# A change to a kernel

A Trainium2 kernel in Tile for eight cores. Each change is traced through the code before it is run; then its result is given, and at the end why.

## The inputs

From the reference program:

~~~python
D_MODEL = 1024
BATCH = 1
SEQ = 512
DEPTH = 1
N_MIXERS = 2
MEM_LEN = 256
D_FF = 2752
LN_EPS = 1e-5
ALPHA = (2 * DEPTH) ** 0.25
BETA_INIT = (8 * DEPTH) ** -0.25
GDN_HEADS = 6
GDN_DK = 128
GDN_DV = 128
GDN_W = GDN_HEADS * GDN_DV
GDN_CONV = 4
GDN_CHUNK = 64
DSA_HEADS = 12
DSA_DH = 64
DSA_W = DSA_HEADS * DSA_DH
DSA_KV_RANK = 256
IDX_HEADS = 8
IDX_DIM = 64
TOPK_MAX = 256
Q_BLOCK = 128
MEM_HEADS = 4
MEM_DH = 64
MEM_W = MEM_HEADS * MEM_DH
GDN_IN = 4 * GDN_W + 2 * GDN_HEADS + MEM_W
DSA_IN = DSA_W + DSA_KV_RANK + IDX_HEADS * IDX_DIM + IDX_DIM + IDX_HEADS + MEM_W
MIX_OUT = GDN_W + MEM_W
kernel_name = "hybrid_gdn_dsa_macaron_deepnorm"
~~~

The reference program's inputs, by name, type and shape, before any split over the cores:

~~~text
x: bfloat16 [1, 512, 1024]
mem: bfloat16 [1, 256, 1024]
l0_ffn1_w_in: bfloat16 [1024, 5504]
l0_ffn1_w_out: bfloat16 [2752, 1024]
l0_ln1_g: bfloat16 [1024]
l0_ln1_b: bfloat16 [1024]
l0_w_in: bfloat16 [1024, 3340]
l0_conv_w: bfloat16 [4, 2304]
l0_a_log: bfloat16 [6]
l0_dt_bias: bfloat16 [6]
l0_onorm_g: bfloat16 [128]
l0_w_mem_kv: bfloat16 [1024, 512]
l0_w_o: bfloat16 [1024, 1024]
l0_ln2_g: bfloat16 [1024]
l0_ln2_b: bfloat16 [1024]
l0_ffn2_w_in: bfloat16 [1024, 5504]
l0_ffn2_w_out: bfloat16 [2752, 1024]
l0_ln3_g: bfloat16 [1024]
l0_ln3_b: bfloat16 [1024]
l1_ffn1_w_in: bfloat16 [1024, 5504]
l1_ffn1_w_out: bfloat16 [2752, 1024]
l1_ln1_g: bfloat16 [1024]
l1_ln1_b: bfloat16 [1024]
l1_w_in: bfloat16 [1024, 1864]
l1_kv_norm_g: bfloat16 [256]
l1_w_uk: bfloat16 [12, 64, 256]
l1_w_uv: bfloat16 [12, 256, 64]
l1_kidx_ln_g: bfloat16 [64]
l1_kidx_ln_b: bfloat16 [64]
l1_w_mem_kv: bfloat16 [1024, 512]
l1_w_o: bfloat16 [1024, 1024]
l1_ln2_g: bfloat16 [1024]
l1_ln2_b: bfloat16 [1024]
l1_ffn2_w_in: bfloat16 [1024, 5504]
l1_ffn2_w_out: bfloat16 [2752, 1024]
l1_ln3_g: bfloat16 [1024]
l1_ln3_b: bfloat16 [1024]
~~~

## The kernel

This version passes the check below. Parts that the changes do not touch are left out, as marked.

~~~python
import numpy as np
import ml_dtypes
from concourse import mybir, bass
ALPHA = 2.0 ** 0.25
G = [list(range(8))]
F32 = mybir.dt.float32
BF = mybir.dt.bfloat16
ACT = mybir.ActivationFunctionType
OP = mybir.AluOpType
AX = mybir.AxisListType
ET_ = mybir.EngineType
ALL = ("core_a", "core_b", "hbm")
FF = 344
KTS = [(0, 128), (128, 128), (256, 88)]
NLVL = 7
KORD = [(b, h) for b in range(4) for h in range(2)]
# ... lines 17 to 21 left out
def _consts():
    p = np.arange(128)
    ident = np.eye(128, dtype=np.float32)
    mask = (p[:, None] <= p[None, :]).astype(np.float32)
    lm = []
    for lv in range(NLVL):
        b = 1 << lv
        j, i = p[:, None], p[None, :]
        lm.append(((j // (2 * b) == i // (2 * b)) & ((j // b) % 2 == 0) & ((i // b) % 2 == 1)).astype(np.float32))
    sel = np.zeros((128, 4, 64), np.float32)
    for c in range(4):
        for r in range(8):
            for t in range(16):
                sel[r * 16 + t, c, c * 16 + t] = 0.5
# ... lines 36 to 43 stand in the diff
    pid = nc.partition_id()
    head = pid % 6
    cb_np, cf_np = _consts()
# ... lines 47 to 58 stand in the diff
        nc.sync.dma_start(out=cb[:, 0:128], in_=cb_d[:, 0:128])
        x_d = ins["x"][0]
        xs = [sp.tile([128, 1024], BF, name=f"xs{c}", tag=f"xs{c}") for c in range(4)]
        xv = x_d.rearrange("(s c t) d -> c s t d", s=8, c=4)
        for c in range(4):
            nc.sync.dma_start(out=xs[c][:], in_=xv[c])
        def load_wi(name, split):
            w = wp.tile([128, 8, 2 * FF], BF, name=name)
# ... lines 67 to 72 left out
        def load_wo(name):
            w = wp.tile([128, 3, 1024], BF, name=name)
# ... lines 75 to 82 left out
        nc.sync.dma_start(out=cb[:, 128:], in_=cb_d[:, 128:])
        cf = wp.tile([128, cf_np.shape[1]], F32, name="cf")
        nc.sync.dma_start(out=cf[:], in_=cf_d[:, :])
        idb = cb[:, 0:128]
        mask01 = cb[:, 128:256]
        lmask = [cb[:, 256 + 128 * l:384 + 128 * l] for l in range(NLVL)]
# ... lines 89 to 99 stand in the diff
        nc.gpsimd.memset(epsq[:], 4e-6 * 128e-5)
# ... lines 101 to 108 stand in the diff
                d = ins[f"l0_ln{i}_{nm}"]
                for h in range(2):
                    nc.sync.dma_start(out=g[h * 64:(h + 1) * 64, j, :], in_=d[h * 512:(h + 1) * 512].unsqueeze(0).to_broadcast([64, 512]))
            return g
        lnr_s = sp.tile([32, 128], BF, name="lnr_s")
        for i, nm in enumerate(("ln1_g", "ln1_b", "ln2_g", "ln2_b")):
            nc.sync.dma_start(out=lnr_s[i * 8:(i + 1) * 8, :], in_=ins["l0_" + nm].rearrange("(k p) -> k p", p=128))
        mem_s = sp.tile([128, 2, 1024], BF, name="mem_s")
        nc.sync.dma_start(out=mem_s[:], in_=ins["mem"][0].rearrange("(c p) d -> p c d", p=128))
        wkv = wp.tile([128, 8, 512], BF, name="wkv")
        nc.sync.dma_start(out=wkv[:], in_=ins["l0_w_mem_kv"].rearrange("(k p) f -> p k f", p=128))
        win = ins["l0_w_in"].rearrange("(k p) f -> p k f", p=128)
        wba = wp.tile([128, 8, 12], BF, name="wba")
        nc.sync.dma_start(out=wba[:], in_=win[:, :, 3072:3084])
        gp_b = sp.tile([128, 2, 6], BF, name="gp_b")
        nc.sync.dma_start(out=gp_b[:, 0, :], in_=ins["l0_a_log"][:].unsqueeze(0).to_broadcast([128, 6]))
        nc.sync.dma_start(out=gp_b[:, 1, :], in_=ins["l0_dt_bias"][:].unsqueeze(0).to_broadcast([128, 6]))
        wqm = wp.tile([128, 8, 256], BF, name="wqm")
        nc.sync.dma_start(out=wqm[:], in_=win[:, :, 3084:3340])
        wg = wp.tile([128, 4, 8, 128], BF, name="wg")
        for m in (1, 0, 2, 3):
            nc.sync.dma_start(out=wg[:, m, :, :], in_=win[:, :, bass.ds(head * 128 + 768 * m, 128)])
        ln1 = load_ln(1)
        ong_b = sp.tile([128, 1], BF, name="ong_b")
        nc.sync.dma_start(out=ong_b[:], in_=ins["l0_onorm_g"][:].unsqueeze(1))
        xT = sp.tile([128, 8, 512], BF, name="xT")
        for k in range(8):
            t = B((128, 512), BF, "xtp")
            for c in range(4):
                nc.tensor.transpose(out=t[:, c * 128:(c + 1) * 128], in_=xs[c][:, k * 128:(k + 1) * 128], identity=idb)
            if k % 2 == 0:
                nc.vector.tensor_copy(xT[:, k, :], t[:])
            else:
                nc.scalar.copy(xT[:, k, :], t[:])
        def ffn_up(rhs, wi, nm):
            hT = sp.tile([128, 3, 512], BF, name=f"hT{nm}", tag="hT")
            ps = [[A(name="g"), A(name="u")] for _ in KTS]
            def m1(m, j, i):
                o, n = KTS[m]
                k, r = rhs[i]
                mm(ps[m][j][0:n, :], lhsT=wi[:, k, j * FF + o:j * FF + o + n], rhs=r, start=(i == 0), stop=(i == 7))
# ... lines 150 to 153 left out
            for m in range(3):
# ... lines 155 to 158 left out
                sg = sp.tile([128, 512], BF, name=f"sg{nm}{m}", tag=f"sg{m}")
                last = nc.scalar.activation(sg[0:n, :], ps[m][0][0:n, :], ACT.Silu)
                nc.vector.tensor_tensor(out=hT[0:n, m, :], in0=sg[0:n, :], in1=ps[m][1][0:n, :], op=OP.mult)
            return hT
        def ffn_down(hT, wo, nm, fill):
            ysend = [sp.tile([128, 4, 512], BF, name=f"ysend{nm}{j}", tag=f"ysend{j}") for j in range(2)]
            yrecv = [sp.tile([128, 4, 512], BF, name=f"yrecv{nm}{j}", tag=f"yrecv{j}") for j in range(2)]
            with tc.collective(replica_groups=G, shared_outs=[y[:] for y in yrecv], sems=2) as cc:
                incs = []
                for j in range(2):
                    for c in range(4):
                        y = A(name="y")
                        for kt, (o, n) in enumerate(KTS):
                            mm(y[:].rearrange("p (h f) -> p h f", h=2), lhsT=hT[0:n, kt, c * 128:(c + 1) * 128],
                               rhs=wo[0:n, kt, :].rearrange("p (h j f) -> p h j f", h=2, j=2)[:, :, j, :], start=(kt == 0), stop=(kt == 2))
                        if c % 2 == 0:
                            nc.vector.tensor_copy(ysend[j][:, c, :], y[:])
                        else:
                            nc.scalar.copy(ysend[j][:, c, :], y[:])
                    incs.append(cc.remote_dma_broadcast_einops(
                        yrecv[j][:].rearrange("p c f -> p (c f)"), ysend[j][:].rearrange("p c f -> p (c f)"),
                        remote_sem=cc.sems[j], rearrange="R (S t) f -> S (R t) f", sizes={"t": 16}))
# ... lines 181 to 219 stand in the diff
                    b = i * 2 + b2
                    nc.tensor.transpose(out=tp[:, b2, :, :].rearrange("p h t -> p (h t)"), in_=zn[:, b * 128:(b + 1) * 128], identity=idb)
                for b2 in range(2):
                    k0, k1 = i * 2 + b2, 4 + i * 2 + b2
                    nc.vector.tensor_scalar(out=snd[i][:, b2, 0, :], in0=tp[:, b2, 0, :], scalar1=gT[:, 0, k0:k0 + 1], scalar2=gT[:, 1, k0:k0 + 1], op0=OP.mult, op1=OP.add)
                    nc.scalar.activation(snd[i][:, b2, 1, :], tp[:, b2, 1, :], ACT.Identity, bias=gT[:, 1, k1:k1 + 1], scale=gT[:, 0, k1:k1 + 1])
            return snd, rcv
        def ln_center(z, s, ln, nm):
            t = sp.tile([128, 512], F32, name=f"lt{nm}", tag="lt")
            for j in range(2):
                sl = slice(j * 256, (j + 1) * 256)
                nc.vector.scalar_tensor_tensor(out=t[:, sl], in0=z[j][:], scalar=s[:, 0:1], in1=ln[:, 0, sl], op0=OP.subtract, op1=OP.mult)
            return t
# ... lines 233 to 235 left out
        cwp = B((128, 12), BF, "cwp")
        nc.tensor.transpose(out=cwp[:], in_=cw_s[:], identity=idb[0:12, 0:12])
        cw = sp.tile([128, 12], F32, name="cw")
        nc.vector.tensor_copy(cw[:], cwp[:])
        diag = wp.tile([128, 12, 128], BF, name="diag")
        for i in range(12):
            nc.gpsimd.tensor_scalar(out=diag[:, i, :], in0=idb, scalar1=cw[:, i:i + 1], scalar2=None, op0=OP.mult)
        qz = sp.tile([128, 2, 128], BF, name="qz")
        nc.gpsimd.memset(qz[:], 0.0)
        raw = [sp.tile([128, 515], BF, name=f"raw{m}") for m in range(3)]
        for m in range(3):
            nc.gpsimd.memset(raw[m][:, 0:3], 0.0)
        yr1 = ffn_down(hT1, wo1, 1, None)
        nc.scalar.preload_act_table_set("natural_log_exp_and_others")
        lnp = B((128, 32), BF, "lnp")
        nc.tensor.transpose(out=lnp[:], in_=lnr_s[:], identity=idb[0:32, 0:32])
        lnT = sp.tile([128, 4, 8], F32, name="lnT")
        nc.vector.tensor_copy(lnT[:], lnp[:].rearrange("p (a k) -> p a k", a=4))
        negA = sp.tile([128, 6], F32, name="negA")
        nc.scalar.activation(negA[:], gp_b[:, 0, :], ACT.Exp)
# ... lines 256 to 262 stand in the diff
            for kk in range(2):
                for c in range(2):
                    nc.tensor.transpose(out=t[:, kk, c, :], in_=mem_s[:, c, (k2 * 2 + kk) * 128:(k2 * 2 + kk + 1) * 128], identity=idb)
            if k2 % 2 == 0:
                nc.scalar.copy(memT[:, k2 * 2:k2 * 2 + 2, :], t[:].rearrange("p a c t -> p a (c t)"))
            else:
# ... lines 269 to 286 stand in the diff
            incs = [bcast(cc, i, rcv1[i][:], snd1[i][:].rearrange("p a h t -> p (a h t)")) for i in range(2)]
            pba = B((128, 2, 6), F32, "pba")
            for i, (b, h) in enumerate(KORD):
                for d in range(2):
                    mm(pba[d * 64:(d + 1) * 64, :, :].rearrange("p a s -> p (a s)"), lhsT=snd1[b // 2][:, b % 2, h, :], rhs=wba[:, h * 4 + b, :], start=(i == 0), stop=(i == 7))
            gt = sp.tile([128, 5, 6], F32, name="gt")
            eb, zz, nz, ez, lz = [gt[:, i, :] for i in range(5)]
            nc.scalar.activation(eb, pba[:, 0, :], ACT.Exp, scale=-1.0)
            nc.vector.tensor_tensor(out=zz, in0=pba[:, 1, :], in1=dtb[:], op=OP.add)
# ... lines 296 to 341 stand in the diff
        H = lambda t, g: t[:, g * 256:(g + 1) * 256]
        C = lambda t, c: t[:, c * 128:(c + 1) * 128]
        def raw_copy(m, p, g, eng):
            o = raw[m][:, 3 + g * 256:3 + (g + 1) * 256]
            if eng == "a":
# ... lines 347 to 368 stand in the diff
        def hold(ap):
            nc.gpsimd.tensor_copy(ap, rcv1[1][0:1, 0, 0:1])
        hold(wo_t[0:1, 0, 0:1])
        nc.sync.dma_start(out=wo_t[:], in_=ins["l0_w_o"].rearrange("(k p) f -> p k f", p=128))
        hold(wi2[0:1, 0, 0:1])
        hold(wi2[0:1, 0, FF:FF + 1])
# ... lines 375 to 378 left out
        nc.sync.dma_start(out=wo2[:, 0:2, :], in_=ins["l0_ffn2_w_out"][0:256, :].rearrange("(k p) f -> p k f", p=128))
        nc.sync.dma_start(out=wo2[0:88, 2, :], in_=ins["l0_ffn2_w_out"][256:344, :])
        ln2, ln3 = load_ln(2), load_ln(3)
        pg = B((128, 8), F32, "pg")
        mm(pg[:, 0:4], lhsT=tri, rhs=graw, start=True, stop=True)
        mm(pg[:, 4:8], lhsT=ones_f, rhs=graw, start=True, stop=True)
# ... lines 385 to 455 stand in the diff
        RHS = sp.tile([128, 4, 256], BF, name="RHS")
        Kd = sp.tile([128, 4, 128], BF, name="Kd")
# ... lines 458 to 552 stand in the diff
        mm(pS[0][:], lhsT=Kd[:, 0, :], rhs=U(0), start=True, stop=True)
        S = [None]
        S.append(sp.tile([128, 128], BF, name="S1"))
        nc.scalar.copy(S[1][:], pS[0][:])
        pM = A((128, 2, 128), F32, "pM")
# ... lines 558 to 563 stand in the diff
            mm(pPT[:, c, :], lhsT=W(c), rhs=QKT[:, c, :], start=True, stop=True)
        PT = sp.tile([128, 4, 128], BF, name="PT")
        for c in (1, 2):
            mm(pS[1][:], lhsT=Kd[:, c, :], rhs=U(c), start=True, stop=False)
            mm(pS[1][:], lhsT=MT[:, c - 1, :], rhs=S[c][:], start=False, stop=True)
            S.append(sp.tile([128, 128], BF, name=f"S{c + 1}"))
            nc.scalar.copy(S[c + 1][:], pS[1][:])
# ... lines 571 to 576 stand in the diff
            mm(o, lhsT=U(c), rhs=QKT[:, c, :], start=True, stop=(c == 0))
            if c > 0:
                mm(o, lhsT=S[c][:], rhs=PT[:, c, :], start=False, stop=True)
        osq = sp.tile([128, 512], BF, name="osq")
        ob_ = sp.tile([128, 512], F32, name="ob_")
        rs2 = sp.tile([128, 512], F32, name="rs2")
        osend = sp.tile([128, 512], BF, name="osend")
        for c in range(3):
            o_mm(c)
        o_mm(3)
        pms = [A(name="pms"), A(name="pmsb")]
        for i, sl in enumerate((slice(0, 384), slice(384, 512))):
            po_ = pO[i][:].rearrange("p c t -> p (c t)")
            n = sl.stop - sl.start
            pm_ = pms[i][:, 0:n]
            nc.scalar.activation(osq[:, sl], po_, ACT.Square)
            nc.vector.tensor_tensor(out=ob_[:, sl], in0=po_, in1=Gt[:, sl], op=OP.mult)
            mm(pm_, lhsT=o1024, rhs=sqq[:, sl], start=True, stop=False)
            mm(pm_, lhsT=o128, rhs=osq[:, sl], start=False, stop=True)
# ... lines 596 to 607 stand in the diff
                for h in range(2):
                    mm(z2[j][h * 64:(h + 1) * 64, :], lhsT=l, rhs=wo_t[:, kt, h * 512 + j * 256:h * 512 + (j + 1) * 256], start=False, stop=(kt == 5))
        w_o(0, (6, 7))
# ... lines 611 to 616 stand in the diff
                cc.wait_inc(cc.sems[i], incs[i], acquire=[rcv2[i][:]])
        x2f = sp.tile([128, 512], F32, name="x2f")
        tf = ln_center(z2, s2, ln2, 2)
        nc.vector.scalar_tensor_tensor(out=x2f[:], in0=tf[:], scalar=s2[:, 4:5], in1=ln2[:, 1, :], op0=OP.mult, op1=OP.add)
        rhs2 = []
# ... lines 622 to 630 stand in the diff
        fin = [sp.tile([128, 8, 256], BF, name=f"fin{j}", tag=f"rcv{j}") for j in range(2)]
        with tc.collective(replica_groups=G, shared_outs=[f[:] for f in fin], sems=2) as cc:
            incs = []
            for j in range(2):
                sl = slice(j * 256, (j + 1) * 256)
                nc.vector.scalar_tensor_tensor(out=x3b[:, sl], in0=tf[:, sl], scalar=s3[:, 4:5], in1=ln3[:, 1, sl], op0=OP.mult, op1=OP.add)
# ... lines 637 to 643 left out
~~~

## The check

Each version is built for the chip and then run in the instruction-level simulator with its race detector on. The run must end, and the outputs must be finite and agree with the reference within bounds. A version can fail by a data race, a semaphore race, a deadlock, NaN or inf, wrong values, a read of memory that it has not written, or a refusal by the build. The simulator fills memory that was never written with NaN and refuses most reads of bytes that still belong to an earlier tile. Tile gives a tile its slot at its first write; tiles of one tag take their slots in the order in which the code first writes them, while other ready work may be reordered; a deadlock over slots is found when the kernel is built. The race detector takes semaphore waits and drains, with what follows from them, as order. Queue order serves between TensorE's matmuls and transposes, except in the row-tile case below; on another engine it does not order a compute instruction's write after an earlier compute instruction's read, whatever the distance. It also counts as data races, when nothing orders them, two engines on one PSUM bank and 32-partition quadrant, reads included; two matmuls from different row tiles of one tiling mode into one bank and quadrant; and two Pool instructions in which different Q7 cores both read or both write the same 16 partitions, the cores being counted from each operand's start partition. A wait on an engine's compute instruction covers its earlier compute instructions. Most reads of SBUF or PSUM bytes last written under another tensor's name are refused, padding included.

## Change 1, to the kernel above

~~~diff
--- before.py
+++ after.py
@@ -36,8 +36,7 @@
     cb = np.concatenate([ident, mask] + lm + [sel.reshape(128, 256), np.full((128, 128), 1 / 128), np.full((128, 128), 1 / 1024)], axis=1).astype(ml_dtypes.bfloat16)
     same = (p[:, None] % 64) == (p[None, :] % 64)
     pm = np.where(same, 0.5, 0.0)
-    pd = np.where(same, np.where(p[:, None] < 64, 0.5, -0.5), 0.0)
-    cf = np.concatenate([mask, pm, pd, ident * ALPHA, np.ones((128, 128))], axis=1).astype(np.float32)
+    cf = np.concatenate([mask, pm, np.ones((128, 128))], axis=1).astype(np.float32)
     return cb, cf
 def kernel(tc, ins, outs):
     nc = tc.nc
@@ -47,12 +46,12 @@
     cb_d = nc.inline_tensor(cb_np, name="cbf")
     cf_d = nc.inline_tensor(cf_np, name="cff")
     with tc.sbuf_pool(name="w", bufs=1) as wp, tc.sbuf_pool(name="s", bufs=1) as sp, \
-            tc.psum_pool(name="pa", bufs=6) as pa, tc.psum_pool(name="pb", bufs=2) as pb, \
+            tc.psum_pool(name="pa", bufs=8) as pa, \
             tc.manual_schedule(engines={ET_.PE, ET_.Activation, ET_.DVE}):
         def A(shape=(128, 512), dt=F32, name="a"):
             return pa.tile(list(shape), dt, name=name, tag="a")
         def B(shape=(128, 512), dt=F32, name="b"):
-            return pb.tile(list(shape), dt, name=name, tag="b")
+            return pa.tile(list(shape), dt, name=name, tag="a")
         mm = nc.tensor.matmul
         nc.scalar.preload_act_table(ACT.Silu)
         cb = wp.tile([128, cb_np.shape[1]], BF, name="cb")
@@ -89,11 +88,11 @@
         so = 256 + 128 * NLVL
         sel = [cb[:, so + c * 64: so + (c + 1) * 64] for c in range(4)]
         o128, o1024 = cb[:, so + 256:so + 384], cb[:, so + 384:so + 512]
-        tri, pmm, pdm, aId, ones_f = [cf[:, 128 * i:128 * (i + 1)] for i in range(5)]
+        tri, pmm, ones_f = [cf[:, 128 * i:128 * (i + 1)] for i in range(3)]
         onesb = wp.tile([128, 1], BF, name="onesb")
         nc.gpsimd.memset(onesb[:], 1.0)
-        mhalf = wp.tile([128, 1], F32, name="mhalf")
-        nc.gpsimd.memset(mhalf[:], -0.5)
+        eps5 = wp.tile([128, 1], F32, name="eps5")
+        nc.gpsimd.memset(eps5[:], 1e-5)
         phalf = wp.tile([128, 4], F32, name="phalf")
         nc.gpsimd.memset(phalf[:], 0.5)
         epsq = wp.tile([128, 1], F32, name="epsq")
@@ -101,8 +100,14 @@
         xres = sp.tile([128, 512], BF, name="xres")
         for h in range(2):
             nc.sync.dma_start(out=xres[h * 64:(h + 1) * 64, :], in_=x_d[bass.ds(pid * 64, 64), h * 512:(h + 1) * 512])
-        xresf = sp.tile([128, 512], F32, name="xresf")
-        nc.gpsimd.tensor_copy(xresf[:], xres[:])
+        def hilo(eng, x, nm):
+            xa = sp.tile([128, 512], F32, name=f"xa{nm}", tag="xa")
+            hl = [sp.tile([128, 512], BF, name=f"hl{nm}{i}") for i in range(2)]
+            eng.tensor_scalar(out=xa[:], in0=x, scalar1=ALPHA, scalar2=None, op0=OP.mult)
+            nc.gpsimd.tensor_copy(hl[0][:], xa[:])
+            nc.gpsimd.tensor_tensor(out=hl[1][:], in0=xa[:], in1=hl[0][:], op=OP.subtract)
+            return hl
+        hl1 = hilo(nc.gpsimd, xres[:], 1)
         def load_ln(i):
             g = wp.tile([128, 2, 512], BF, name=f"ln{i}")
             for j, nm in enumerate(("g", "b")):
@@ -181,39 +186,44 @@
                 for j in range(2):
                     cc.wait_inc(cc.sems[j], incs[j], acquire=[yrecv[j][:]])
             return yrecv
-        def residual(resf):
+        def residual(hl):
             z = [A((128, 256), name=f"z{j}") for j in range(2)]
             for j in range(2):
-                for h in range(2):
-                    mm(z[j][h * 64:(h + 1) * 64, :], lhsT=aId[:, h * 64:(h + 1) * 64], rhs=resf[:, j * 256:(j + 1) * 256], start=True, stop=False)
+                for i in range(2):
+                    for h in range(2):
+                        mm(z[j][h * 64:(h + 1) * 64, :], lhsT=idb[:, h * 64:(h + 1) * 64], rhs=hl[i][:, j * 256:(j + 1) * 256], start=(i == 0), stop=False)
             return z
         def sel_reduce(z, yrecv, j):
             for c in range(4):
                 for h in range(2):
                     mm(z[j][h * 64:(h + 1) * 64, :], lhsT=sel[c], rhs=yrecv[j][:, c, h * 256:(h + 1) * 256], start=False, stop=(c == 3))
-        def ln_stats(z, nm, between):
+        def ln_stats(z, nm, between, after=None):
             st = sp.tile([128, 2, 6], F32, name=f"st{nm}")
             for j in range(2):
                 between(j)
                 nc.vector.bn_stats(st[:, j, :], z[j][:])
             mv = sp.tile([128, 2], F32, name=f"mv{nm}")
             nc.vector.bn_aggr(mv[:], st[:])
-            pst = B((128, 4), F32, "pst")
-            mm(pst[:, 0:2], lhsT=pmm, rhs=mv[:], start=True, stop=True)
-            mm(pst[:, 2:4], lhsT=pdm, rhs=mv[:], start=True, stop=True)
+            pst = B((128, 2), F32, "pst")
+            mm(pst[:], lhsT=pmm, rhs=mv[:], start=True, stop=True)
+            if after:
+                after()
             s = sp.tile([128, 6], F32, name=f"s{nm}")
-            nc.vector.tensor_copy(s[:, 0:3], pst[:, 0:3])
-            nc.vector.scalar_tensor_tensor(out=s[:, 3:4], in0=s[:, 2:3], scalar=s[:, 2:3], in1=s[:, 1:2], op0=OP.mult, op1=OP.add)
-            nc.vector.tensor_scalar(out=s[:, 3:4], in0=s[:, 3:4], scalar1=1e-5, scalar2=None, op0=OP.add)
-            nc.gpsimd.tensor_tensor(out=s[:, 4:5], in0=s[:, 3:4], in1=mhalf[:], op=OP.pow)
+            nc.vector.tensor_tensor(out=s[:, 1:2], in0=mv[:, 0:1], in1=pst[:, 0:1], op=OP.subtract)
+            nc.vector.scalar_tensor_tensor(out=s[:, 2:3], in0=s[:, 1:2], scalar=s[:, 1:2], in1=pst[:, 1:2], op0=OP.mult, op1=OP.add)
+            nc.scalar.activation(s[:, 3:4], s[:, 2:3], ACT.Ln, bias=eps5[:])
+            nc.scalar.activation(s[:, 4:5], s[:, 3:4], ACT.Exp, scale=-0.5)
+            nc.vector.tensor_copy(s[:, 0:1], pst[:, 0:1])
             return s
-        def ln_gather(z, s, gT, nm):
+        def ln_gather(z, s, gT, nm, mid=None):
             nc.vector.scalar_tensor_tensor(out=s[:, 5:6], in0=s[:, 0:1], scalar=-1.0, in1=s[:, 4:5], op0=OP.mult, op1=OP.mult)
             zn = sp.tile([128, 512], BF, name=f"zn{nm}", tag="zn")
             nc.vector.tensor_scalar(out=zn[:, 0:256], in0=z[0][:], scalar1=s[:, 0:1], scalar2=s[:, 4:5], op0=OP.subtract, op1=OP.mult)
             nc.scalar.activation(zn[:, 256:512], z[1][:], ACT.Identity, bias=s[:, 5:6], scale=s[:, 4:5])
             snd = [sp.tile([128, 2, 2, 64], BF, name=f"snd{nm}{i}", tag=f"snd{i}") for i in range(2)]
             rcv = [sp.tile([128, 8, 256], BF, name=f"rcv{nm}{i}", tag=f"rcv{i}") for i in range(2)]
+            if mid:
+                mid()
             for i in range(2):
                 tp = B((128, 2, 2, 64), BF, "gtp")
                 for b2 in range(2):
@@ -256,7 +266,7 @@
         dtb = sp.tile([128, 6], F32, name="dtb")
         nc.vector.tensor_copy(dtb[:], gp_b[:, 1, :])
         nc.vector.tensor_scalar(out=negA[:], in0=negA[:], scalar1=-1.0, scalar2=None, op0=OP.mult)
-        z1 = residual(xresf)
+        z1 = residual(hl1)
         memT = sp.tile([128, 8, 256], BF, name="memT")
         for k2 in range(4):
             t = B((128, 2, 2, 128), BF, "mtp")
@@ -269,18 +279,17 @@
                 nc.vector.tensor_copy(memT[:, k2 * 2:k2 * 2 + 2, :], t[:].rearrange("p a c t -> p a (c t)"))
         KT = sp.tile([128, 2, 256], BF, name="KT")
         Vm = sp.tile([128, 2, 256], BF, name="Vm")
-        def mem_k():
-            pk = A((128, 2, 256), F32, "pk")
-            for m in range(2):
-                for k in range(8):
-                    mm(pk[:, m, :], lhsT=wkv[:, k, m * 128:(m + 1) * 128], rhs=memT[:, k, :], start=(k == 0), stop=(k == 7))
-            nc.scalar.mul(KT[:], pk[:], 0.125)
-        def between1(j):
-            sel_reduce(z1, yr1, j)
-            if j == 0:
-                mem_k()
-        s1 = ln_stats(z1, 1, between=between1)
-        snd1, rcv1 = ln_gather(z1, s1, lnT[:, 0:2, :], 1)
+        pk = A((128, 2, 256), F32, "pk")
+        pv = A((128, 2, 256), F32, "pv")
+        def mem_k(m):
+            for k in range(8):
+                mm(pk[:, m, :], lhsT=wkv[:, k, m * 128:(m + 1) * 128], rhs=memT[:, k, :], start=(k == 0), stop=(k == 7))
+        def mem_v(mt):
+            for k in range(8):
+                mm(pv[:, mt, :], lhsT=memT[:, k, mt * 128:(mt + 1) * 128], rhs=wkv[:, k, 256:512], start=(k == 0), stop=(k == 7))
+        s1 = ln_stats(z1, 1, lambda j: sel_reduce(z1, yr1, j), after=lambda: mem_k(0))
+        snd1, rcv1 = ln_gather(z1, s1, lnT[:, 0:2, :], 1, mid=lambda: mem_k(1))
+        nc.scalar.mul(KT[:], pk[:], 0.125)
         grc = sp.tile([128, 8, 12], F32, name="grc")
         gsn = sp.tile([128, 2, 6], F32, name="gsn")
         with tc.collective(replica_groups=G, shared_outs=[r[:] for r in rcv1] + [grc[:]], sems=3) as cc:
@@ -296,46 +305,45 @@
             nc.vector.scalar_tensor_tensor(out=nz, in0=zz, scalar=-1.0, in1=zz, op0=OP.mult, op1=OP.min)
             nc.scalar.activation(ez, nz, ACT.Exp)
             nc.scalar.activation(lz, ez, ACT.Ln, bias=1.0)
+            nc.scalar.preload_act_table(ACT.Tanh)
             nc.vector.tensor_scalar(out=eb, in0=eb, scalar1=1.0, scalar2=None, op0=OP.add)
-            nc.vector.reciprocal(gsn[:, 0, :], eb)
+            nc.vector.reciprocal(eb, eb)
+            nc.vector.tensor_scalar(out=gsn[:, 0, :], in0=eb, scalar1=-1.0, scalar2=None, op0=OP.mult)
             nc.vector.scalar_tensor_tensor(out=lz, in0=zz, scalar=0.0, in1=lz, op0=OP.max, op1=OP.add)
             nc.vector.tensor_tensor(out=gsn[:, 1, :], in0=lz, in1=negA[:], op=OP.mult)
             incs.append(bcast(cc, 2, grc[:], gsn[:].rearrange("p a s -> p (a s)")))
             for i, r in enumerate((rcv1[0], rcv1[1], grc)):
                 cc.wait_inc(cc.sems[i], incs[i], acquire=[r[:]])
-        x1f = sp.tile([128, 512], F32, name="x1f")
-        tf = ln_center(z1, s1, ln1, 1)
-        nc.vector.scalar_tensor_tensor(out=x1f[:], in0=tf[:], scalar=s1[:, 4:5], in1=ln1[:, 1, :], op0=OP.mult, op1=OP.add)
-        pv = A((128, 2, 256), F32, "pv")
-        for mt in range(2):
-            for k in range(8):
-                mm(pv[:, mt, :], lhsT=memT[:, k, mt * 128:(mt + 1) * 128], rhs=wkv[:, k, 256:512], start=(k == 0), stop=(k == 7))
-        nc.scalar.copy(Vm[:], pv[:])
         pq = B((128, 2, 64), F32, "pq")
         for m in range(2):
             for i, (b, h) in enumerate(KORD):
                 mm(pq[:, m, :], lhsT=wqm[:, h * 4 + b, m * 128:(m + 1) * 128], rhs=snd1[b // 2][:, b % 2, h, :], start=(i == 0), stop=(i == 7))
         for hh in range(2):
             nc.vector.tensor_copy(qz[hh * 64:(hh + 1) * 64, :, hh * 64:(hh + 1) * 64], pq[hh * 64:(hh + 1) * 64, :, :])
+        mem_v(0)
         psc = A((128, 2, 256), F32, "psc")
         for m in range(2):
             mm(psc[:, m, :], lhsT=qz[:, m, :], rhs=KT[:, m, :], start=True, stop=True)
+        x1f = sp.tile([128, 512], F32, name="x1f")
+        tf = ln_center(z1, s1, ln1, 1)
+        nc.vector.scalar_tensor_tensor(out=x1f[:], in0=tf[:], scalar=s1[:, 4:5], in1=ln1[:, 1, :], op0=OP.mult, op1=OP.add)
         nmx = sp.tile([128, 2], F32, name="nmx")
         nc.vector.tensor_reduce(out=nmx[:], in_=psc[:], axis=AX.X, op=OP.max, negate=True)
         pe_ = sp.tile([128, 2, 256], BF, name="pe_")
         sm = sp.tile([128, 4], F32, name="sm")
         for m in range(2):
             nc.scalar.activation(pe_[:, m, :], psc[:, m, :], ACT.Exp, bias=nmx[:, m:m + 1], accum_out=sm[:, m:m + 1])
-        nc.scalar.preload_act_table(ACT.Tanh)
         nc.vector.reciprocal(sm[:, 2:4], sm[:, 0:2])
         for m in range(2):
-            nc.vector.tensor_scalar(out=pe_[:, m, :], in0=pe_[:, m, :], scalar1=sm[:, 2 + m:3 + m], scalar2=None, op0=OP.mult)
-        def proj(m):
+            nc.gpsimd.tensor_scalar(out=pe_[:, m, :], in0=pe_[:, m, :], scalar1=sm[:, 2 + m:3 + m], scalar2=None, op0=OP.mult)
+        def proj_start(m):
             p = A(name="proj")
-            for i, (b, h) in enumerate(KORD):
-                o = ((b % 2) * 2 + h) * 64
-                mm(p[:], lhsT=wg[:, m, h * 4 + b, :], rhs=rcv1[b // 2][:, :, o:o + 64], start=(i == 0), stop=(i == 7))
-            return p
+            def step(a, n):
+                for i in range(a, a + n):
+                    b, h = KORD[i]
+                    o = ((b % 2) * 2 + h) * 64
+                    mm(p[:], lhsT=wg[:, m, h * 4 + b, :], rhs=rcv1[b // 2][:, :, o:o + 64], start=(i == 0), stop=(i == 7))
+            return p, step
         sil = [sp.tile([128, 512], BF, name=f"sil{m}") for m in range(3)]
         th = [sp.tile([128, 512], F32, name=f"th{m}", tag=f"xs{m}") for m in range(4)]
         qT, kT, vT = sil
@@ -347,22 +355,19 @@
                 nc.scalar.copy(o, H(p, g))
             else:
                 nc.vector.tensor_copy(o, H(p, g))
-        def conv_mm(m, pc, a, n):
-            for j in range(4):
+        def conv_mm(m, pc, a, n, js=range(4)):
+            for j in js:
                 mm(pc[:, a:a + n], lhsT=diag[:, j * 3 + m, :], rhs=raw[m][:, j + a:j + a + n], start=(j == 0), stop=(j == 3))
         def silu2(m, pc, a, n):
             nc.scalar.activation(th[m][:, a:a + n], pc[:, a:a + n], ACT.Tanh, scale=0.5)
             nc.vector.scalar_tensor_tensor(out=sil[m][:, a:a + n], in0=th[m][:, a:a + n], scalar=1.0, in1=pc[:, a:a + n], op0=OP.add, op1=OP.mult)
-        pk_ = proj(1)
-        raw_copy(1, pk_, 0, "a")
-        raw_copy(1, pk_, 1, "d")
+        pk_, stepk = proj_start(1)
+        stepk(0, 8)
         gsel = sp.tile([128, 2, 4], F32, name="gsel")
         gv = grc[:].rearrange("p (c two) (w s) -> p two w c s", two=2, w=2)
         for hf in range(2):
             nc.vector.tensor_copy(gsel[hf * 64:(hf + 1) * 64].unsqueeze(3), gv[hf * 64:(hf + 1) * 64, hf, :, :, bass.ds(head, 1)])
-        beta, graw = gsel[:, 0, :], gsel[:, 1, :]
-        for nm, shp in (("wo_t", None),):
-            pass
+        nbeta, graw = gsel[:, 0, :], gsel[:, 1, :]
         wo_t = wp.tile([128, 8, 1024], BF, name="wo_t")
         wi2 = wp.tile([128, 8, 2 * FF], BF, name="wi2")
         wo2 = wp.tile([128, 3, 1024], BF, name="wo2")
@@ -385,71 +390,72 @@
         pR = A((128, 4, 128), F32, "pR")
         for c in range(4):
             mm(pR[:, c, :], lhsT=graw[:, c:c + 1].to_broadcast([128, 128]), rhs=tri, start=True, stop=True)
-        pcK = A(name="pcK")
-        conv_mm(1, pcK, 0, 256)
-        conv_mm(1, pcK, 256, 256)
-        pq_ = proj(0)
+        raw_copy(1, pk_, 0, "a")
+        raw_copy(1, pk_, 1, "d")
+        pcK = [A((128, 256), name=f"pcK{g}") for g in range(2)]
+        for g in range(2):
+            for j in range(4):
+                mm(pcK[g][:], lhsT=diag[:, j * 3 + 1, :], rhs=raw[1][:, j + g * 256:j + g * 256 + 256], start=(j == 0), stop=(j == 3))
         gx = sp.tile([128, 3, 4], F32, name="gx")
         nc.vector.tensor_copy(gx[:, 0:3:2, :], pg[:].rearrange("p (a c) -> p a c", a=2))
-        nc.vector.tensor_tensor(out=gx[:, 1, :], in0=gx[:, 2, :], in1=gx[:, 0, :], op=OP.subtract)
-        eg = sp.tile([128, 3, 4], F32, name="eg")
-        nc.scalar.activation(eg[:], gx[:], ACT.Exp)
         ET = sp.tile([128, 4, 128], F32, name="ET")
-        silu2(1, pcK, 0, 256)
         for c in range(4):
             nc.vector.tensor_scalar(out=ET[:, c, :], in0=pR[:, c, :], scalar1=gx[:, 0, c:c + 1], scalar2=0.0, op0=OP.subtract, op1=OP.min)
-            if c == 1:
-                silu2(1, pcK, 256, 256)
+        nc.vector.tensor_tensor(out=gx[:, 1, :], in0=gx[:, 2, :], in1=gx[:, 0, :], op=OP.subtract)
         nc.scalar.activation(ET[:, 0:2], ET[:, 0:2], ACT.Exp)
-        nc.scalar.activation(ET[:, 2:4], ET[:, 2:4], ACT.Exp)
-        ETm = sp.tile([128, 4, 128], F32, name="ETm")
-        nc.gpsimd.tensor_tensor(out=ETm[:], in0=ET[:], in1=mask01.unsqueeze(1).to_broadcast([128, 4, 128]), op=OP.mult)
+        eg = sp.tile([128, 3, 4], F32, name="eg")
         sq = sp.tile([128, 512], BF, name="sq")
         cols = sp.tile([128, 5, 4], F32, name="cols")
         ss, rs_, w_c, wn, v_c = [cols[:, i, :] for i in range(5)]
         NT = sp.tile([128, 4, 128], BF, name="NT")
         NTm = [sp.tile([128, 4, 128], BF, name=f"NTm{l}") for l in range(NLVL)]
-        for g in range(2):
-            cs = slice(2 * g, 2 * g + 2)
-            pA_ = A((128, 2, 128), F32, "pA_")
-            for i in range(2):
-                mm(pA_[:, i, :], lhsT=C(kT, 2 * g + i), rhs=C(kT, 2 * g + i), start=True, stop=True)
-            nc.vector.tensor_tensor(out=H(sq, g), in0=H(kT, g), in1=H(kT, g), op=OP.mult)
-            pss = B((128, 2), F32, "pss")
-            for i in range(2):
-                mm(pss[:, i:i + 1], lhsT=C(sq, 2 * g + i), rhs=onesb[:], start=True, stop=True)
-            nc.vector.tensor_scalar(out=ss[:, cs], in0=pss[:], scalar1=4e-6, scalar2=None, op0=OP.add)
-            nc.vector.reciprocal(rs_[:, cs], ss[:, cs])
-            nc.vector.tensor_tensor(out=w_c[:, cs], in0=beta[:, cs], in1=rs_[:, cs], op=OP.mult)
-            nc.vector.tensor_scalar(out=wn[:, cs], in0=w_c[:, cs], scalar1=-1.0, scalar2=None, op0=OP.mult)
-            for i in range(2):
-                c = 2 * g + i
-                nc.vector.scalar_tensor_tensor(out=NT[:, c, :], in0=pA_[:, i, :], scalar=wn[:, c:c + 1], in1=ET[:, c, :], op0=OP.mult, op1=OP.mult)
         mb2 = lambda l: lmask[l].unsqueeze(1).to_broadcast([128, 2, 128])
         idb2 = idb.unsqueeze(1).to_broadcast([128, 2, 128])
-        X, Z = [None, None], [None, None]
+        X, Z, P1 = [None, None], [None, None], [None, None]
         def xz(nm, g, lv):
             return sp.tile([128, 2, 128], BF, name=f"{nm}{g}_{lv}", tag=f"{nm}{g}_{lv % 2}")
         def vcopy(o, i):
             nc.vector.tensor_copy(o, i)
         def acopy(o, i):
             nc.scalar.copy(o, i)
+        pq_, stepq = proj_start(0)
+        pA_ = [None, None]
         for g in range(2):
-            gs = slice(2 * g, 2 * g + 2)
-            for l in range(NLVL):
-                eng = nc.vector if l < 2 else nc.gpsimd
-                eng.tensor_tensor(out=NTm[l][:, gs], in0=NT[:, gs], in1=mb2(l), op=OP.mult)
+            nc.scalar.activation(H(th[1], g), pcK[g][:], ACT.Tanh, scale=0.5)
+            nc.vector.scalar_tensor_tensor(out=H(kT, g), in0=H(th[1], g), scalar=1.0, in1=pcK[g][:], op0=OP.add, op1=OP.mult)
+            nc.vector.tensor_tensor(out=H(sq, g), in0=H(kT, g), in1=H(kT, g), op=OP.mult)
+            if g == 0:
+                nc.scalar.activation(ET[:, 2:4], ET[:, 2:4], ACT.Exp)
+        nc.scalar.activation(eg[:], gx[:], ACT.Exp)
+        for g in range(2):
+            cs = slice(2 * g, 2 * g + 2)
+            stepq(0 if g == 0 else 5, 5 if g == 0 else 3)
+            pA_[g] = A((128, 2, 128), F32, "pA_")
+            pss = B((128, 2), F32, "pss")
+            for i in range(2):
+                mm(pA_[g][:, i, :], lhsT=C(kT, 2 * g + i), rhs=C(kT, 2 * g + i), start=True, stop=True)
+            for i in range(2):
+                mm(pss[:, i:i + 1], lhsT=C(sq, 2 * g + i), rhs=onesb[:], start=True, stop=True)
+            nc.vector.tensor_scalar(out=ss[:, cs], in0=pss[:], scalar1=4e-6, scalar2=None, op0=OP.add)
+            nc.vector.reciprocal(rs_[:, cs], ss[:, cs])
+            nc.vector.tensor_tensor(out=wn[:, cs], in0=nbeta[:, cs], in1=rs_[:, cs], op=OP.mult)
+            for i in range(2):
+                c = 2 * g + i
+                nc.vector.scalar_tensor_tensor(out=NT[:, c, :], in0=pA_[g][:, i, :], scalar=wn[:, c:c + 1], in1=ET[:, c, :], op0=OP.mult, op1=OP.mult)
+            for l in (0, 1):
+                nc.vector.tensor_tensor(out=NTm[l][:, cs], in0=NT[:, cs], in1=mb2(l), op=OP.mult)
                 if l == 0:
                     Z[g] = xz("Z", g, 0)
-                    nc.vector.tensor_tensor(out=Z[g][:], in0=NTm[0][:, gs], in1=idb2, op=OP.add)
-        for g in range(2):
-            pX = A((128, 2, 128), F32, "pX")
-            for i in range(2):
-                mm(pX[:, i, :], lhsT=Z[g][:, i, :], rhs=idb, start=True, stop=True)
-            X[g] = xz("X", g, 0)
-            (acopy if g == 0 else vcopy)(X[g][:], pX[:])
+                    nc.vector.tensor_tensor(out=Z[g][:], in0=NTm[0][:, cs], in1=idb2, op=OP.add)
+        for l in range(2, NLVL):
+            for g in range(2):
+                cs = slice(2 * g, 2 * g + 2)
+                eng = nc.vector if (l, g) == (2, 0) else nc.gpsimd
+                eng.tensor_tensor(out=NTm[l][:, cs], in0=NT[:, cs], in1=mb2(l), op=OP.mult)
+        nc.gpsimd.tensor_scalar(out=w_c, in0=wn, scalar1=-1.0, scalar2=None, op0=OP.mult)
+        nc.gpsimd.tensor_tensor(out=v_c, in0=ss, in1=phalf[:], op=OP.pow)
         eR = sp.tile([128, 4, 128], F32, name="eR")
-        st_ = {}
+        ETm = sp.tile([128, 4, 128], F32, name="ETm")
         qdT = sp.tile([128, 512], BF, name="qdT")
         sqq = sp.tile([128, 512], BF, name="sqq")
         QKT = sp.tile([128, 4, 128], BF, name="QKT")
@@ -458,95 +464,134 @@
         Gt = sp.tile([128, 512], F32, name="Gt")
         ong = sp.tile([128, 1], F32, name="ong")
         kt_s = sp.tile([128, 4, 128], BF, name="kt_s")
-        vt_s = sp.tile([128, 4, 128], BF, name="vt_s")
         omT = sp.tile([128, 2, 64], BF, name="omT")
         pT = sp.tile([128, 2, 2, 128], BF, name="pT")
-        def f1():
-            raw_copy(0, pq_, 0, "a")
-            raw_copy(0, pq_, 1, "a")
-            st_["pv"] = proj(2)
+        T = {}
+        def work():
+            p, sv = proj_start(2)
+            nc.scalar.copy(raw[0][:, 3:259], H(pq_, 0))
+            sv(0, 2); yield
+            nc.scalar.copy(raw[0][:, 259:515], H(pq_, 1))
+            sv(2, 2); yield
             nc.scalar.activation(eR[:], pR[:], ACT.Exp)
-        def f2():
-            pc = A(name="pcQ")
-            conv_mm(0, pc, 0, 512)
-            silu2(0, pc, 0, 512)
+            sv(4, 2); yield
+            sv(6, 2); yield
+            pc = [A((128, 256), name=f"pcQ{g}") for g in range(2)]
+            for g in range(2):
+                for j in range(4):
+                    mm(pc[g][:], lhsT=diag[:, j * 3, :], rhs=raw[0][:, j + g * 256:j + g * 256 + 256], start=(j == 0), stop=(j == 3))
+                nc.scalar.activation(H(th[0], g), pc[g][:], ACT.Tanh, scale=0.5)
+                nc.scalar.copy(raw[2][:, 3 + g * 256:259 + g * 256], H(p, g))
+                yield
+            for g in range(2):
+                nc.vector.scalar_tensor_tensor(out=H(qT, g), in0=H(th[0], g), scalar=1.0, in1=pc[g][:], op0=OP.add, op1=OP.mult)
+            pgt, sg_ = proj_start(3)
+            sg_(0, 2); yield
+            sg_(2, 2); yield
             nc.gpsimd.tensor_tensor(out=qdT[:], in0=qT[:], in1=eR[:].rearrange("p c t -> p (c t)"), op=OP.mult)
-            nc.scalar.copy(raw[2][:, 3:515], st_["pv"][:])
-        def f3():
-            st_["pg"] = proj(3)
-            pc = A(name="pcV")
-            conv_mm(2, pc, 0, 512)
-            silu2(2, pc, 0, 512)
-        def f4():
-            pQ = A((128, 4, 128), F32, "pQ")
-            for c in range(4):
-                mm(pQ[:, c, :], lhsT=C(kT, c), rhs=C(qT, c), start=True, stop=True)
-            nc.vector.tensor_tensor(out=QKT[:], in0=pQ[:], in1=ETm[:], op=OP.mult)
+            sg_(4, 2); yield
+            sg_(6, 2)
+            nc.gpsimd.tensor_tensor(out=ETm[:], in0=ET[:], in1=mask01.unsqueeze(1).to_broadcast([128, 4, 128]), op=OP.mult)
+            yield
+            pc = [A((128, 256), name=f"pcV{g}") for g in range(2)]
+            for g in range(2):
+                for j in range(4):
+                    mm(pc[g][:], lhsT=diag[:, j * 3 + 2, :], rhs=raw[2][:, j + g * 256:j + g * 256 + 256], start=(j == 0), stop=(j == 3))
+                nc.scalar.activation(H(th[2], g), pc[g][:], ACT.Tanh, scale=0.5)
+                yield
             ktp = B((128, 4, 128), BF, "ktp")
             for c in range(4):
                 nc.tensor.transpose(out=ktp[:, c, :], in_=C(kT, c), identity=idb)
+            for g in range(2):
+                nc.vector.scalar_tensor_tensor(out=H(vT, g), in0=H(th[2], g), scalar=1.0, in1=pc[g][:], op0=OP.add, op1=OP.mult)
             nc.scalar.copy(kt_s[:], ktp[:])
             for c in range(4):
                 nc.gpsimd.tensor_scalar(out=RHS[:, c, 128:256], in0=kt_s[:, c, :], scalar1=eg[:, 0, c:c + 1], scalar2=None, op0=OP.mult)
+            for c in range(4):
                 nc.gpsimd.tensor_scalar(out=Kd[:, c, :], in0=kt_s[:, c, :], scalar1=eg[:, 1, c:c + 1], scalar2=None, op0=OP.mult)
-        def f5():
+            yield
+            nc.scalar.activation(th[3][:], pgt[:], ACT.Tanh, scale=0.5)
+            nc.scalar.preload_act_table_set("natural_log_exp_and_others")
             vtp = B((128, 4, 128), BF, "vtp")
             for c in range(4):
                 nc.tensor.transpose(out=vtp[:, c, :], in_=C(vT, c), identity=idb)
             nc.vector.tensor_scalar(out=v_c, in0=v_c, scalar1=0.5, scalar2=None, op0=OP.mult)
+            yield
             for c in range(4):
                 nc.scalar.mul(RHS[:, c, 0:128], vtp[:, c, :], v_c[:, c:c + 1])
-            nc.scalar.activation(th[3][:], st_["pg"][:], ACT.Tanh, scale=0.5)
-            nc.vector.scalar_tensor_tensor(out=Gt[:], in0=th[3][:], scalar=1.0, in1=st_["pg"][:], op0=OP.add, op1=OP.mult)
-            nc.scalar.preload_act_table_set("natural_log_exp_and_others")
+                if c == 1:
+                    yield
+            nc.vector.scalar_tensor_tensor(out=Gt[:], in0=th[3][:], scalar=1.0, in1=pgt[:], op0=OP.add, op1=OP.mult)
             nc.vector.tensor_scalar(out=ong[:], in0=ong_b[:], scalar1=0.5, scalar2=None, op0=OP.mult)
             nc.gpsimd.tensor_scalar(out=Gt[:], in0=Gt[:], scalar1=ong[:], scalar2=None, op0=OP.mult)
-        def f6():
+            yield
+            pQ = A((128, 4, 128), F32, "pQ")
+            for c in range(4):
+                mm(pQ[:, c, :], lhsT=C(kT, c), rhs=C(qT, c), start=True, stop=True)
+            yield
+            nc.vector.tensor_tensor(out=QKT[:], in0=pQ[:], in1=ETm[:], op=OP.mult)
             nc.scalar.activation(sqq[:], qT[:], ACT.Square, scale=1.31072 ** 0.5)
+            yield
+            mem_v(1)
+            nc.scalar.copy(Vm[:], pv[:])
+            yield
             ppt = B((128, 2, 2, 128), BF, "ppt")
             for m in range(2):
                 for mt in range(2):
                     nc.tensor.transpose(out=ppt[:, m, mt, :], in_=pe_[:, m, mt * 128:(mt + 1) * 128], identity=idb)
-            nc.vector.tensor_copy(pT[:], ppt[:])
-            po = B((128, 2, 128), F32, "po")
-            for m in range(2):
-                for mt in range(2):
-                    mm(po[:, m, :], lhsT=Vm[:, mt, m * 128:(m + 1) * 128], rhs=pT[:, m, mt, :], start=(mt == 0), stop=(mt == 1))
-            for hh in range(2):
-                nc.vector.tensor_copy(omT[hh * 64:(hh + 1) * 64, :, :], po[hh * 64:(hh + 1) * 64, :, hh * 64:(hh + 1) * 64])
-        nc.gpsimd.tensor_tensor(out=v_c, in0=ss, in1=phalf[:], op=OP.pow)
-        fills = [f1, f2, f3, f4, f5, f6]
+            T["ppt"] = ppt
+            yield
+        wk = work()
+        fill = lambda n=1: [next(wk, None) for _ in range(n)]
+        pP, pX, pZ = [None, None], [None, None], [None, None]
+        def x0(g):
+            pX[g] = A((128, 2, 128), F32, "pX")
+            for i in range(2):
+                mm(pX[g][:, i, :], lhsT=Z[g][:, i, :], rhs=idb, start=True, stop=True)
+            X[g] = xz("X", g, 0)
+            (acopy if g == 0 else vcopy)(X[g][:], pX[g][:])
+        def p_step(g, l):
+            pP[g] = A((128, 2, 128), F32, "pP")
+            for i in range(2):
+                mm(pP[g][:, i, :], lhsT=idb, rhs=idb, start=True, stop=False)
+                mm(pP[g][:, i, :], lhsT=NTm[l][:, 2 * g + i, :], rhs=X[g][:, i, :], start=False, stop=True)
+            P1[g] = xz("P", g, l)
+            (acopy if g == 0 else vcopy)(P1[g][:], pP[g][:])
+        def y_step(g, l):
+            nX, nZ = xz("X", g, l), xz("Z", g, l)
+            if l < NLVL - 1:
+                pX[g] = A((128, 2, 128), F32, "pX")
+                for i in range(2):
+                    mm(pX[g][:, i, :], lhsT=Z[g][:, i, :], rhs=P1[g][:, i, :], start=True, stop=True)
+                (vcopy if g == 0 else acopy)(nX[:], pX[g][:])
+            pZ[g] = A((128, 2, 128), F32, "pZ")
+            for i in range(2):
+                mm(pZ[g][:, i, :], lhsT=P1[g][:, i, :], rhs=Z[g][:, i, :], start=True, stop=True)
+            (acopy if g == 0 else vcopy)(nZ[:], pZ[g][:])
+            X[g], Z[g] = nX, nZ
+        x0(0)
+        fill()
+        p_step(0, 1)
+        x0(1)
+        fill()
         for l in range(1, NLVL):
-            P1, pY = [None, None], [None, None]
-            for g in range(2):
-                pP = A((128, 2, 128), F32, "pP")
-                for i in range(2):
-                    mm(pP[:, i, :], lhsT=idb, rhs=idb, start=True, stop=False)
-                    mm(pP[:, i, :], lhsT=NTm[l][:, 2 * g + i, :], rhs=X[g][:, i, :], start=False, stop=True)
-                P1[g] = xz("P", g, l)
-                (acopy if g == 0 else vcopy)(P1[g][:], pP[:])
-            for g in range(2):
-                pY[g] = A((128, 2, 2, 128), F32, "pY")
-                nX, nZ = xz("X", g, l), xz("Z", g, l)
-                if l < NLVL - 1:
-                    for i in range(2):
-                        mm(pY[g][:, 0, i, :], lhsT=Z[g][:, i, :], rhs=P1[g][:, i, :], start=True, stop=True)
-                    (vcopy if g == 0 else acopy)(nX[:], pY[g][:, 0])
-                for i in range(2):
-                    mm(pY[g][:, 1, i, :], lhsT=P1[g][:, i, :], rhs=Z[g][:, i, :], start=True, stop=True)
-                (acopy if g == 0 else vcopy)(nZ[:], pY[g][:, 1])
-                X[g], Z[g] = nX, nZ
-            fills[l - 1]()
+            y_step(0, l)
+            p_step(1, l)
+            fill(2)
+            if l < NLVL - 1:
+                p_step(0, l + 1)
+            y_step(1, l)
+            fill(2)
+        for _ in wk:
+            pass
         UW = sp.tile([128, 4, 256], BF, name="UW")
-        for g in range(2):
-            pU = A((128, 2, 256), F32, "pU")
-            for i in range(2):
-                c = g * 2 + i
-                mm(pU[:, i, :], lhsT=Z[g][:, i, :], rhs=RHS[:, c, :], start=True, stop=True)
-                if i == 0:
-                    nc.vector.tensor_scalar(out=UW[:, c, :], in0=pU[:, i, :], scalar1=w_c[:, c:c + 1], scalar2=None, op0=OP.mult)
-                else:
-                    nc.scalar.mul(UW[:, c, :], pU[:, i, :], w_c[:, c:c + 1])
+        for c in range(4):
+            pU = A((128, 256), F32, "pU")
+            mm(pU[:], lhsT=Z[c // 2][:, c % 2, :], rhs=RHS[:, c, :], start=True, stop=True)
+            if c % 2 == 0:
+                nc.vector.tensor_scalar(out=UW[:, c, :], in0=pU[:], scalar1=w_c[:, c:c + 1], scalar2=None, op0=OP.mult)
+            else:
+                nc.scalar.mul(UW[:, c, :], pU[:], w_c[:, c:c + 1])
         U = lambda c: UW[:, c, 0:128]
         W = lambda c: UW[:, c, 128:256]
         pS = [B((128, 128), F32, "pS") for c in range(2)]
@@ -558,6 +603,7 @@
         MT = sp.tile([128, 2, 128], BF, name="MT")
         for i, c in enumerate((1, 2)):
             mm(pM[:, i, :], lhsT=W(c), rhs=Kd[:, c, :], start=True, stop=True)
+        for i, c in enumerate((1, 2)):
             nc.vector.scalar_tensor_tensor(out=MT[:, i, :], in0=idb, scalar=eg[:, 2, c:c + 1], in1=pM[:, i, :], op0=OP.mult, op1=OP.subtract)
         pPT = A((128, 4, 128), F32, "pPT")
         for c in range(1, 4):
@@ -571,6 +617,11 @@
             if c == 1:
                 nc.vector.tensor_tensor(out=PT[:, 1:4], in0=qdT[:].rearrange("p (c t) -> p c t", c=4)[:, 1:4], in1=pPT[:, 1:4], op=OP.subtract)
                 pS[1] = B((128, 128), F32, "pS")
+        nc.vector.tensor_copy(pT[:], T["ppt"][:])
+        po = B((128, 2, 128), F32, "po")
+        for m in range(2):
+            for mt in range(2):
+                mm(po[:, m, :], lhsT=Vm[:, mt, m * 128:(m + 1) * 128], rhs=pT[:, m, mt, :], start=(mt == 0), stop=(mt == 1))
         pO = [A((128, 3, 128), F32, "pOa"), B((128, 1, 128), F32, "pOb")]
         def o_mm(c):
             o = pO[c // 3][:, c % 3, :]
@@ -596,12 +647,14 @@
             nc.scalar.activation(rs2[:, sl], pm_, ACT.Ln, bias=epsq[:])
             nc.scalar.activation(rs2[:, sl], rs2[:, sl], ACT.Exp, scale=-0.5)
             nc.vector.tensor_tensor(out=osend[:, sl], in0=ob_[:, sl], in1=rs2[:, sl], op=OP.mult)
+        for hh in range(2):
+            nc.vector.tensor_copy(omT[hh * 64:(hh + 1) * 64, :, :], po[hh * 64:(hh + 1) * 64, :, hh * 64:(hh + 1) * 64])
+        hl2 = hilo(nc.gpsimd, x1f[:], 2)
         orecv = sp.tile([128, 8, 64], BF, name="orecv")
         with tc.collective(replica_groups=G, shared_outs=[orecv[:]], sems=1) as cc:
             inc = cc.remote_dma_broadcast_einops(orecv[:], osend[:], remote_sem=cc.sems[0], rearrange="R p (S t) -> S p R t")
             cc.wait_inc(cc.sems[0], inc, acquire=[orecv[:]])
-        nc.scalar.preload_act_table(ACT.Silu)
-        z2 = residual(x1f)
+        z2 = residual(hl2)
         def w_o(j, kts):
             for kt in kts:
                 l = omT[:, kt - 6, :] if kt >= 6 else orecv[:, kt, :]
@@ -611,6 +664,7 @@
         w_o(1, (6, 7))
         s2 = ln_stats(z2, 2, lambda j: w_o(j, range(6)))
         snd2, rcv2 = ln_gather(z2, s2, lnT[:, 2:4, :], 2)
+        nc.scalar.preload_act_table(ACT.Silu)
         with tc.collective(replica_groups=G, shared_outs=[r[:] for r in rcv2], sems=2) as cc:
             incs = [bcast(cc, i, rcv2[i][:], snd2[i][:].rearrange("p a h t -> p (a h t)")) for i in range(2)]
             for i in range(2):
@@ -622,9 +676,11 @@
         for b, h in KORD:
             o = ((b % 2) * 2 + h) * 64
             rhs2.append((h * 4 + b, rcv2[b // 2][:, :, o:o + 64].rearrange("p r (c t) -> p c r t", c=4)))
+        hl3 = hilo(nc.gpsimd, x2f[:], 3)
         hT2 = ffn_up(rhs2, wi2, 2)
         yr2 = ffn_down(hT2, wo2, 2, None)
-        z3 = residual(x2f)
+        nc.scalar.preload_act_table_set("natural_log_exp_and_others")
+        z3 = residual(hl3)
         s3 = ln_stats(z3, 3, between=lambda j: sel_reduce(z3, yr2, j))
         tf = ln_center(z3, s3, ln3, 3)
         x3b = sp.tile([128, 512], BF, name="x3b")
~~~

### Trace

1. The hunks, in order.
- Constants: cf shrinks to `mask, pm, ones`.
- Pools: `pb` goes; `pa` gets 8 slots, and `B` uses tag "a".
- `mhalf` becomes `eps5`. `xresf` becomes `hilo` (tag "xa", tiles `hl1`, `hl2`, `hl3`).
- `residual` uses bf16 `idb`. `ln_stats` uses one `pst` of two columns plus Ln and Exp. `ln_gather` gains `mid`.
- `pk` is filled in halves by `mem_k`, `pv` by `mem_v`. gsn row 0 becomes minus beta. The Tanh preload moves up.
- `proj_start` steps a projection. `pcK` becomes two tiles.
- The generator `work` replaces f1 to f6. `pU` is one tile per chunk.
- `pT`, `po` and `omT` move late. Preloads move around phases 2 and 3.

2. Constants. The slice list `for i in range(3)` gives tri = mask, pmm = pm, ones_f = ones, in the concatenation's order. `pdm` and `aId` have no printed user left. Some lines are unseen, but `mhalf`, `xresf` and `beta` likewise lose every printed reader.

3. Is hi/lo right? `xa = ALPHA*x`, `hl[0]` its bf16, `hl[1] = xa - hl[0]`. The identity matmuls add both in fp32 PSUM, so the error is about 2^-17 relative. `start=(i == 0)` runs for h=0 and then h=1: output partitions 0-63 and 64-127. The Trainium skill's PSUM page says that first_mm clears bits over the bank and the quadrants written, so h=1's start leaves quadrants 0 and 1 alone. At i=1 both halves accumulate. All operands have 128 rows, so no second row tile appears.

4. Pool operands in `hilo`: xres, x1f, x2f, xa and hl are all SBUF tiles starting at partition 0, so each Q7 core keeps its own partitions. xa has one slot; its three uses follow each other, and each is released by Pool reads that precede the next use in code. x1f is written before hl2, x2f before hl3. Nothing reads unwritten bytes.

5. `ln_stats`: s1 = m - mean, s2 = s1² + mean variance, and the other half's deviation has the same square, so s2 is the joint variance. `Ln` with bias eps5, then `Exp` with scale -0.5, gives (var+1e-5)^-0.5. `s[:, 0:1]` is copied from pst before `ln_gather` reads it. Each DVE instruction has only one tensor input from PSUM (`pst`). Column 5 is written before the Identity activation uses it. `ln_center` takes column 0 as before.

6. Tables. natural_log_exp is preloaded before ln 1; Ln for lz precedes the Tanh preload. After it come Exp (pe_, ET, eg, eR), Tanh, Square and copies; the ScalarE page lists tanh in exp_and_others. The last Tanh is th[3], and the natural_log set follows. ln 2 runs under it, then Silu, then natural_log again before ln 3. A missing set would in any case be loaded by the compiler's pass, by that page.

7. Sign. gsn row 0 = -1/(1+exp(-z)) = -beta; `wn = nbeta*rs_`; `w_c = -wn`. These equal the old values. `reciprocal(eb, eb)` works in place at equal addresses with no overlap shift.

8. Could eight slots of one tag deadlock? PE, ACT and DVE run in code order, so live tiles are counted from first write to last access in code.
- ffn_up: six g/u tiles. Then z1 (2) plus a transient mtp; then pst, pk, gtp.
- mem_v(0): z1 (2), pv. psc makes four; z1 is released by ln_center.
- pk_, pg, pR: with pv, four. raw_copy frees pk_; pcK adds two: pv, pg, pR, pcK0, pcK1 = 5.
- Loop g=0: pcK is read out before it; pv, pR, pq_, pA0, pss0 = 5. pA0 and pss0 are consumed in that trip.
- x0(0): pX, copied at once. First fill: p added: pv, pR, pq_, p = 4.
- Middle, piece 12: pv, pgt, pcV0, pcV1 = 4, plus one chain tile.
- Last pieces: pv, pgt, vtp; then pQ; then ppt.
- Tail: ppt, pS, pM, pPT; later po, pOa, pOb, pms = 4; then z2.

The count stays below 8 throughout, so every wait for a slot is on instructions earlier in code.

9. Generator count. Yields: four for sv, two pcQ, three for sg_ (0, 2, 4), one after ETm, two pcV, one ktp, one vtp, one at c == 1, one Gt, one pQ, one QKT, one mem_v, one ppt = 20. Calls: 1 + 1 + 6*4 = 26; `next(wk, None)` tolerates exhaustion. So ppt is written and `T["ppt"]` exists before its read.

10. Order inside `work`. raw[0] columns 3-258 and 259-514 are copied in pieces 1 and 2. pcQ0 reads columns j..j+255, at most 258; pcQ1 reads 256+j..511+j, at most 514. The pads 0:3 were memset. `p` is complete at sv(6,2) before `raw[2]` copies it. qT is written before qdT, pQ and sqq. vT precedes vtp; eg and kt_s precede RHS and Kd; ETm precedes QKT; w_c precedes UW. All are first written before their reads.

11. Chain, trip l=1: y_step(0,1) uses Z(0), P1(1), and writes X and Z at tags _1. p_step(1,1) reads X[1] level 0, made by x0(1). p_step(0,2) reads X[0] level 1 and NTm[2]. Trip l=2 writes tags _0, whose level 0 readers (p_step 1, y_step 1) are earlier. P at l=3 reuses P's slot of l=1, read in y_step l=1. At l=6, p_step(0,7) is skipped by `if l < NLVL - 1`, and X is not written and not read. Finally Z[c//2] is level 6 for both.

12. Split accumulations. `mem_k(1)` and `mem_v(1)` issue start in a bank whose other half is finished; the PSUM page says only bits clear, not data, so the finished half survives. No open group shares that bank. Each proj step group has its own bank, with start at i=0 and stop at i=7 (stepk 8 in one call, stepq 5+3, sv and sg_ 2×4).

13. Bank conflicts. Two live tiles do not share a bank with one bank per slot. Readers on ACT and DVE of one tile (pcK, pk_, pO) are pairs inside a tensor, which get ordered by bank overlap tracking. GpSimd's new work (pe_, w_c, hl) has no PSUM operand.

14. Space. Added: xa 2048 and six hl of 1024 = 8192 bytes. Removed: xresf 2048, vt_s 1024, cf 1024. Growth is 4096 bytes per partition against tiles that add to roughly 175 KiB, so the limit is not near.

15. Weighing. No fault was found. The riskiest new access is the single-tag PSUM ring, with pv held from mem_v(0) to `nc.scalar.copy(Vm[:], pv[:])`; it closes because chain tiles are copied out at once and at most about six are live. Some unseen lines and the collectives' internals stay open. The forecast is a pass.

Verdict before the run: it passes the check (chance of passing: 83 in 100).

### Result

The version was refused by the build.

~~~text
ValueError: Not enough space for pool "s" with 126.1875 kb per partition, max_allocated=0 in MemoryType.SB. There was 124.28125 kb per partition left
Pool allocated at kernel.py:56
~~~

## Trying a fix

The build says pool "s" asks for 126.1875 kb per partition and 124.28125 kb is left, so it is 1.90625 kb too large. Here pool "s" with bufs=1 keeps one slot per tag, and an untagged tile takes its name as tag. In `hilo`, `name=f"hl{nm}{i}"` therefore makes six slots of 1024 bytes over the three calls, beside `xa` of 2048. Dropping `xresf` (2048) and `vt_s` (1024) leaves a growth of 5120 bytes in "s"; the smaller `cf` frees 1024 in "w". A repair must free at least 1952 bytes. Each pair is last read by its own `residual`, before the next `hilo` in code, so one tag per half serves all three and frees 4096. Other tiles need no new reuse.

~~~diff
--- before.py
+++ after.py
@@ -103,5 +103,5 @@
         def hilo(eng, x, nm):
             xa = sp.tile([128, 512], F32, name=f"xa{nm}", tag="xa")
-            hl = [sp.tile([128, 512], BF, name=f"hl{nm}{i}") for i in range(2)]
+            hl = [sp.tile([128, 512], BF, name=f"hl{nm}{i}", tag=f"hl{i}") for i in range(2)]
             eng.tensor_scalar(out=xa[:], in0=x, scalar1=ALPHA, scalar2=None, op0=OP.mult)
             nc.gpsimd.tensor_copy(hl[0][:], xa[:])
~~~

Pool "s" falls by 4 kb to 122.1875 kb, 2.09375 kb under the space left. The new waits run from Pool's writes of the second and third pairs to the tensor reads in the preceding `residual`; those reads stand earlier in code, so no cycle closes. Every `hl` tile is written whole before it is read. What remains is a fault behind the allocation error, most likely in the eight-slot PSUM ring or in left-out lines; the printed order shows none. Chance of passing: 84 in 100.

The patched version passed the check.

The run confirms that one shared pair of `hl` tiles brings pool "s" within the space left and that no second fault shows in the check. The patched version was not run on a chip. The patch cures the fault for the check. It adds no new order: `x1f` and `x2f`, the sources of the later pairs, already depend on the `residual` matmuls that read the earlier pair. The whole change is kept.

## Why change 1 failed

The rule comes from the language: tiles of one tag share `bufs` slots, here their pool's, and an untagged tile here takes its name as tag. With `bufs=1`, a helper that puts its call argument in an untagged name takes new space at every call with a new argument. Before the change, one untagged `xresf` served here and the kernel had 2144 bytes per partition to spare, less than the net growth of 4096.

On a chip. The build refuses this version, so no program exists and nothing reaches a chip.

The trace in hindsight. Step 14 went wrong. Its growth of 4096 bytes is right, but "tiles that add to roughly 175 KiB, so the limit is not near" was never summed.

The printed tiles of "w" alone add to 85568 bytes, or 83.5625 KiB, counting the four small ones at 32 bytes each. Among them are `wo_t` 16384, two `wi` tiles of 11008, two `wo` tiles of 6144, `wkv` 8192 and `wg` 8192. With the message's figure for "s" the demand is 209.75 KiB, about 35 KiB above the guess. The SBUF page of the Trainium skill gives about 208 KiB usable on trn2. The printed tiles of "s", each rounded up to a multiple of 32 bytes, add to 128960 bytes even without the unprinted `cw_s`; with "w" that is 209.5 KiB, so the same sum would have shown the limit passed.

Step 14 did count the six untagged `hl` slots; only its total was wrong. The conclusion of step 8, that the PSUM slots do not deadlock, is borne out by the patched version, and the yield count of step 9 (20 against 26 calls) recounts correctly.

To carry over. When a change adds SBUF tiles to a kernel, sum all SBUF pools that are open together in bytes per partition against about 208 KiB. Without `offset=`, count each tag once at its largest tile, times its `bufs`, and each differently named untagged tile, a name with a call argument in it included, as a tag of its own.
